# A change to a kernel

A Trainium2 kernel in raw Bass for eight cores. Each change is traced through the code before it is run; then its result is given, and at the end why.

## The inputs

From the reference program:

~~~python
D_MODEL = 1024
BATCH = 1
SEQ = 1024
DEPTH = 1
CHUNK = 64
Q_BLOCK = 128
HEAD_DIM = 64
NORM_EPS = 1e-6
DA_HEADS = 4
DA_QK_WIDTH = DA_HEADS * 2 * HEAD_DIM
DA_V_WIDTH = DA_HEADS * 2 * HEAD_DIM
SW_HEADS = 8
SW_KV_HEADS = 2
SW_WINDOW = 128
SW_PREV_CHUNKS = SW_WINDOW // CHUNK - 1
SW_Q_WIDTH = SW_HEADS * HEAD_DIM
SW_KV_WIDTH = SW_KV_HEADS * HEAD_DIM
SSM_INNER = D_MODEL
SSM_HEAD_DIM = 64
SSM_HEADS = SSM_INNER // SSM_HEAD_DIM
SSM_GROUPS = 2
SSM_STATE = 128
SSM_CONV = 4
SSM_CONV_DIM = SSM_INNER + 2 * SSM_GROUPS * SSM_STATE
MLP_HIDDEN = 4 * D_MODEL
N_BRANCHES = 3
IN_SPLITS = (DA_QK_WIDTH, DA_QK_WIDTH, DA_V_WIDTH,
             SW_Q_WIDTH, SW_KV_WIDTH, SW_KV_WIDTH,
             SSM_INNER, SSM_CONV_DIM, SSM_HEADS,
             N_BRANCHES * D_MODEL)
D_IN_PROJ = sum(IN_SPLITS)
BRANCH_WIDTHS = (DA_V_WIDTH, SW_Q_WIDTH, SSM_INNER)
BRANCH_IN = sum(BRANCH_WIDTHS)
N_ALIBI_HEADS = SW_HEADS + DA_HEADS
SW_SLOPES = ALIBI_SLOPES[:SW_HEADS]
~~~

The reference program's inputs, by name, type and shape, before any split over the cores:

~~~text
x: float32 [1, 1024, 1024]
c: float32 [1, 1024]
ada_w: float32 [1, 1024, 6144]
ada_b: float32 [1, 6144]
norm_mix_g: float32 [1, 1024]
w_in: float32 [1, 1024, 7952]
da_lambda_q1: float32 [1, 64]
da_lambda_k1: float32 [1, 64]
da_lambda_q2: float32 [1, 64]
da_lambda_k2: float32 [1, 64]
da_subln_g: float32 [1, 128]
sw_sinks: float32 [1, 8]
ssm_conv_w: float32 [1, 4, 1536]
ssm_conv_b: float32 [1, 1536]
ssm_dt_bias: float32 [1, 16]
ssm_A_log: float32 [1, 16]
ssm_D: float32 [1, 16]
ssm_norm_g: float32 [1, 1024]
w_branch: float32 [1, 2048, 1024]
w_out: float32 [1, 1024, 1024]
norm_mlp_g: float32 [1, 1024]
w_mlp1: float32 [1, 1024, 4096]
w_mlp2: float32 [1, 4096, 1024]
final_norm_g: float32 [1024]
~~~

## The kernel

This version passes the check below. Parts that the changes do not touch are left out, as marked.

~~~python
from contextlib import ExitStack
import numpy as np
import concourse.bass as bass
from concourse import mybir
F32 = mybir.dt.float32
F32R = mybir.dt.float32r
ALU = mybir.AluOpType
ACT = mybir.ActivationFunctionType
AX = mybir.AxisListType
CORES = 8
P = 128
T = 1024
D = 1024
KT = D // P
NB = T // P
OWN = T - P
HALF = 512
EPS = 1e-6
HD = 64
# ... lines 20 to 25 left out
TAPS = 4
# ... lines 27 to 31 left out
JOB_UNITS = ([("conv0", ["conv0"]), ("conv1", ["conv1"]), ("conv2", ["conv2"]), ("conv3", ["conv3"])]
# ... lines 33 to 37 left out
             + [job for i, g in enumerate(("c0", "c1", "b0"))
# ... lines 39 to 44 left out
             + [("branch_b0", ["branch_b00", "branch_b01"]), ("turn_da", []), ("branch_b1", ["branch_b10", "branch_b11"])]
# ... lines 46 to 51 left out
JOBS = [name for name, _ in JOB_UNITS]
JOB = {name: j for j, name in enumerate(JOBS)}
UNITS = [u for _, us in JOB_UNITS for u in us]
_at = UNITS.index("out00")
UNITS[_at:_at + 8] = [f"out{h}{2 * part + i}" for part in range(2) for h in range(2) for i in range(2)]
UNIT = {u: n for n, u in enumerate(UNITS)}
UNITS_OF = {name: [UNIT[u] for u in us] for name, us in JOB_UNITS}
LAST_UNIT = {}
for _j, _name in enumerate(JOBS):
    LAST_UNIT[_name] = max([UNIT[u] for _, us in JOB_UNITS[:_j + 1] for u in us])
N_UNITS = len(UNITS)
RAW = 4
MORE_RAW = 6
RAW_STAGES = [(0, RAW), ((UNIT["gate_a00"] + RAW) // RAW * RAW, RAW + 3)]
RAW_STAGES.append((RAW_STAGES[1][0] + 2 * RAW_STAGES[1][1], RAW + MORE_RAW))
RAW_SLOT, RAW_LOAD = [], []
for _n in range(N_UNITS):
    _from, _count = [stage for stage in RAW_STAGES if stage[0] <= _n][-1]
# ... lines 70 to 75 stand in the diff
MIX_PIECES = 2 * KT
MIX_BUFFERS = 8
MIX_GROUPS = 4
ADA_AFTER = {"conv1": 4, "conv2": 2, "conv3": 3, "conv4": 2, "conv5": 3, "conv6": 2, "conv7": 2, "C": 2, "conv8": 2, "conv9": 2,
             "k0": 2, "gate_c0": 2, "k1": 2, "gate_c1": 2}
MODS = 6 * KT
def lo_on_pool(n):
    if n < 2:
        return False
    if UNIT["branch_c00"] <= n < UNIT["up00"]:
        return False
    return n < UNIT["gate_c00"] or n % 3 == 0
# ... lines 88 to 94 stand in the diff
C_CONV = C_ADAB + MODS
CONV_BLOCKS = 12
C_D = C_CONV + CONV_BLOCKS * (TAPS + 1)
C_SUBLN = C_D + HEADS
C_DTB = C_SUBLN + 1
C_ALOG = C_DTB + HEADS
C_SINK = C_ALOG + HEADS
C_VALID = C_SINK + SW_HEADS
# ... lines 103 to 114 left out
def build(nc, x_in, x_own_in, mix_in, ada_in, w_in, dt_in, par_in, con_in, da_tab, sw_tab, lam_in, fin_in, out):
    with ExitStack() as ctx:
        def sb(name, shape, dt=F32):
            return ctx.enter_context(nc.sbuf_tensor(name, shape, dt))
        h_hi = sb("h_hi", [P, KT, T], F32R)
        h_lo = sb("h_lo", [P, KT, T], F32R)
        raw = sb("raw", [P, RAW, D])
        w_hi = sb("w_hi", [P, SPLIT, D], F32R)
        w_lo = sb("w_lo", [P, SPLIT, D], F32R)
# ... lines 124 to 130 left out
        bias = sb("bias", [P, T])
# ... lines 132 to 143 left out
        a_da = sb("a_da", [P, 1])
# ... lines 145 to 152 left out
        swm = sb("swm", [P, 6, SW_HEADS])
        sums = sb("sums", [P, 8])
        id_ = con[:, K_ID:K_ID + P]
        tri = con[:, K_TRI:K_TRI + P]
        low = con[:, K_LOW:K_LOW + P]
        sum_parts = con[0:2 * HEADS, K_SUM:K_SUM + HEADS]
        group_rows = con[:, K_SEL:K_SEL + 1]
        c_sb = par[:, C_C:C_C + KT]
# ... lines 161 to 166 stand in the diff
        softmax_map = [ring[:, 0], maps[:, 0], maps[:, 1], maps[:, 2]]
        branch_gate = {"c": gates[:, 0], "b": gates[:, 1], "a": gates[:, 2]}
        maps_turned = [ybuf, swb, bias, xtok]
        acc = [ctx.enter_context(nc.psum_tensor(f"acc{i}", [P, T], F32)) for i in range(2)]
        tr = ctx.enter_context(nc.psum_tensor("tr", [P, T], F32))
        st = ctx.enter_context(nc.psum_tensor("st", [P, T], F32))
        st0, ms = st[:, 0:HALF], st[:, HALF:T]
        mix_columns = ms[:, 3 * P:3 * P + 2 * KT]
        mod_columns = ms[:, 2 * P:2 * P + MODS]
        rstd = maps[:, 0, :]
        mix_buffers = [swb[:], bias[:], raw[:, 2], raw[:, 3]] + [ring[:, n] for n in range(ADA_RING)]
        S = {}
        for name in """par_in con_in lam_in wdt_in x_in0 x_in1 x_in2 x_in3 x_in4 x_in5 x_in6 x_in7
# ... lines 180 to 182 left out
            hi_ready lo_pool lo_dve unit_done v_done turn_done acc_free0 acc_free1
# ... lines 184 to 191 left out
            o_hi_c o_hi_b o_hi_a merged merged_turned merged_hi merged_lo
            x1_ready x1_sq x1_ms x1_root x1_norm x1_turned x2_full x2_full_dve x2_hi x2_lo
            hid_ready hid_turned hid_hi hid_lo f_ready f_sq f_ms f_root f_gained f_inverted f_out f_out_act""".split():
            S[name] = ctx.enter_context(nc.semaphore(name))
        x_in_s = [S[f"x_in{n}"] for n in range(KT)]
        mix_s = [S[f"mix_in{n}"] for n in range(MIX_BUFFERS)]
        raw_s = [S[f"raw_in{n}"] for n in range(RAW + MORE_RAW)]
        ada_s = [S[f"ada_in{n}"] for n in range(ADA_RING)]
# ... lines 200 to 205 stand in the diff
            return raw_s[RAW_SLOT[n]], 16 * RAW_LOAD[n]
        def lo_ready(n):
            return (S["lo_pool"] if lo_on_pool(n) else S["lo_dve"]), LO_COUNT[n]
        def job_done(name):
            if name in ("v0", "v2"):
                return S["v_done"], int(name[1]) // 2 + 1
            if UNITS_OF[name]:
                return S["unit_done"], LAST_UNIT[name] + 1
            return S["turn_done"], 1 + sum(not UNITS_OF[j] and j[0] != "v" for j in JOBS[:JOB[name]])
        def freed(name):
            return acc_free[JOB[name] % 2], JOB[name] // 2 + 1
        def result(name):
            return acc[JOB[name] % 2]
        def own_tokens(ap, k):
            return ap[:, k, OWN:T]
        def o_tile(ap, j):
# ... lines 222 to 230 left out
        def _(sp):
            def mix_piece(q):
                if q >= MIX_BUFFERS:
                    sp.wait_ge(S["mix_fed"], q - MIX_BUFFERS + 1)
                sp.dma_start(mix_buffers[q % MIX_BUFFERS], mix_in[q]).then_inc(mix_s[q % MIX_BUFFERS], 16)
            def ada_piece(p):
                slot = p % ADA_RING
                if p < ADA_RING:
                    sp.wait_ge(S["mix_fed"], MIX_PIECES - ADA_RING + p + 1)
                elif slot == ADA_PIECES - 1:
                    sp.wait_ge(S["ada_cols"], p // ADA_PIECES)
                else:
                    sp.wait_ge(S["ada_step"], p - ADA_RING + 2)
                sp.dma_start(ring[:, slot, :], ada_in[p]).then_inc(ada_s[slot], 16)
            sp.dma_start(par[:], par_in).then_inc(S["par_in"], 16)
            for k in range(KT):
                sp.dma_start(area[:, k, :], x_in[k]).then_inc(x_in_s[k], 16)
            sp.dma_start(con[:], con_in).then_inc(S["con_in"], 16)
            sp.dma_start(ybuf[:, 0:4 * HD], lam_in).then_inc(S["lam_in"], 16)
            sp.dma_start(ybuf[:, HALF:HALF + KT * HEADS], dt_in).then_inc(S["wdt_in"], 16)
            for q in range(MIX_PIECES):
                if q in (0, 4):
                    sp.dma_start(raw_unit(q // 4), w_in[q // 4]).then_inc(raw_loaded(q // 4)[0], 16)
                mix_piece(q)
            for n in (2, 3):
                sp.wait_ge(S["mix_fed"], MIX_PIECES - MIX_BUFFERS + n + 1)
                sp.dma_start(raw_unit(n), w_in[n]).then_inc(raw_loaded(n)[0], 16)
            sp.wait_ge(S["x_scaled"], KT)
            sp.dma_start(maps[:, 0:2, :].rearrange("p a t -> p (a t)"), sw_tab).then_inc(S["sw_tab_in"], 16)
# ... lines 260 to 266 stand in the diff
                                 (S["da_turned"], 2), (S["da_turned"], 3))[RAW_SLOT[n] - RAW])
                sp.dma_start(raw_unit(n), w_in[n]).then_inc(raw_loaded(n)[0], 16)
                for _ in range(due.get(n, 0)):
                    ada_piece(piece)
                    piece += 1
            sp.wait_ge(S["f_out"], 1)
            sp.dma_start(out[:, HALF:T], area[:, 3, HALF:T]).then_inc(S["out_saved"], 16)
            sp.wait_ge(S["out_saved"], 32)
# ... lines 275 to 290 stand in the diff
                    pe.wait_ge(*freed(JOBS[JOB[name] - 2]))
            def columns_job(name, where, moving_ready=None, ks=range(KT)):
                if ks[0] == 0:
                    buffer_free(name)
                for i, n in enumerate(UNITS_OF[name]):
                    split_ready(n)
                    at, start, stop = where(i)
                    pieces = [(c, min(c + HALF, stop)) for c in range(start, stop, HALF)]
                    for k in ks:
                        if moving_ready is not None:
                            moving_ready(k)
                        w = slice(k * P, (k + 1) * P)
                        for t, (wt, h) in enumerate(((w_hi, h_hi), (w_hi, h_lo), (w_lo, h_hi))):
                            for a, z in pieces:
                                mm = pe.matmul(result(name)[:, at + a - start:at + z - start], wt[:, n % SPLIT, w], h[:, k, a:z],
                                               start=k == 0 and t == 0, stop=k == KT - 1 and t == 2)
                    if ks[-1] == KT - 1:
                        mm.then_inc(S["unit_done"], 1)
            def rows_job(name, tile_of, first=0, tile_ready=None, part=None):
                units = UNITS_OF[name]
                if part is None or part[0] == 0:
                    buffer_free(name)
                for i in part or range(len(units)):
                    n = units[i]
                    split_ready(n)
                    for kk in range(2):
                        k = first + 2 * i + kk
                        if tile_ready is not None:
                            tile_ready(k)
                        w = slice(kk * HALF, (kk + 1) * HALF)
# ... lines 321 to 326 stand in the diff
                for j in range(4):
                    at = HALF + j * P
                    mm = pe.matmul(dst[:, j:j + 1], ring[:, ADA_RING - 1, at:at + P], ones[:, 0:1], start=True, stop=True)
                mm.then_inc(S["ada_cols"], 1)
            def ada_rest(n):
                section, half = ADA_SUMS[n]
                at = section * KT + half * 4
                ada_columns(n, mod_columns[:, at:at + 4])
            def mix_rows(j):
                for t in range(2):
                    q, at = 2 * j + t, (j % 2) * 2 * P + t * P
                    pe.wait_ge(mix_s[q % MIX_BUFFERS], 16 * (q // MIX_BUFFERS) + 16)
                    for k in range(KT):
                        g = 32 * (k % MIX_GROUPS)
                        mm = pe.matmul(st[g:g + 32, at:at + P], c_sb[:, k:k + 1].to_broadcast([P, 32]),
# ... lines 342 to 344 left out
            def mix_turn(j):
# ... lines 346 to 348 left out
                for t in range(2):
                    at = (j % 4) * 2 * P + t * P
                    mm = pe.matmul(mix_columns[:, t * KT + j:t * KT + j + 1], xtok[:, at:at + P], group_rows, start=True, stop=True)
# ... lines 352 to 370 left out
            def turn(i):
                pe.wait_ge(*freed(f"conv{i}"))
# ... lines 373 to 377 left out
            def state(i):
# ... lines 379 to 385 left out
                for c in range(NB - 1):
                    blk = slice(c * P, (c + 1) * P)
                    mm = pe.matmul(st[:, (i % 4) * P:(i % 4 + 1) * P], area[:, btok[g], blk], area[:, xd[i % 2], blk],
# ... lines 389 to 392 left out
            def dt_window(ks):
# ... lines 394 to 396 left out
                for k in ks:
                    for t, x in enumerate((h_hi, h_lo)):
# ... lines 399 to 435 left out
            rows_job("z0", own_tokens)
# ... lines 437 to 444 left out
            rows_job("z1", own_tokens)
# ... lines 446 to 461 left out
            rows_job("swq", own_tokens)
            turn(9)
            state(6)
            buffer_free("swkv")
            for n in UNITS_OF["swkv"]:
                split_ready(n)
            for c in range(2):
                for k in range(KT):
                    n, w = UNITS_OF["swkv"][k // 4], slice((k % 4) * 2 * P, (k % 4 + 1) * 2 * P)
                    for t, (x, wt) in enumerate(((h_hi, w_hi), (h_hi, w_lo), (h_lo, w_hi))):
                        mm = pe.matmul(result("swkv")[:, c * 2 * P:(c + 1) * 2 * P], x[:, k, OWN - P + c * P:OWN + c * P],
                                       wt[:, n % SPLIT, w], start=k == 0 and t == 0, stop=k == KT - 1 and t == 2)
            mm.then_inc(S["unit_done"], 2)
            rows_job("q", own_tokens)
            state(7)
            ada_rest(5)
            def turn_job(name, tiles, src):
                buffer_free(name)
                for j in range(tiles):
                    mm = pe.transpose(result(name)[:, j * P:(j + 1) * P], src[:, j * P:(j + 1) * P], id_)
                mm.then_inc(S["turn_done"], 1)
            def spread_sums(g):
# ... lines 484 to 508 left out
            buffer_free("turn_swqk")
            pe.wait_ge(*freed("swq"))
            pe.wait_ge(*freed("swkv"))
            for j in range(6):
                src = qda[:, j * P:(j + 1) * P] if j < 4 else area[:, 1, j * P:(j + 1) * P]
                mm = pe.transpose(result("turn_swqk")[:, j * P:(j + 1) * P], src, id_)
# ... lines 515 to 517 left out
            pe.wait_ge(*freed("q"))
# ... lines 519 to 525 left out
            rows_job("gate_c0", own_tokens)
# ... lines 527 to 529 left out
            rows_job("gate_c1", own_tokens)
# ... lines 531 to 535 left out
            def sw_scores(r):
                pe.wait_ge(*freed("turn_swqk"))
# ... lines 538 to 551 left out
            def sw_attend(r):
                pe.wait_ge(S["sw_turned_sb"], r + 1)
                pe.wait_ge(S["sw_biased"], 2)
                for i in range(4):
                    g, j = i // 2, 2 * r + i % 2
                    s = 2 * j + g
                    for c in range(2):
                        at = HALF + (2 + c) * P + g * HD
                        mm = pe.matmul(st0[:, s * HD:(s + 1) * HD], area[:, 6 + r, (2 * i + c) * P:(2 * i + c + 1) * P],
                                       swb[:, at:at + HD], start=c == 0, stop=c == 1)
                mm.then_inc(S["sw_out"], 1)
            def da_scores(h):
                pe.wait_ge(*freed("turn_q"))
                pe.wait_ge(*freed(f"k{h}"))
                for m, psum in enumerate((st, tr)):
# ... lines 567 to 578 left out
            def values(j):
                name, first = f"v{j}", j % 2 == 0
                units = UNITS_OF["v1" if j < 2 else "v3"]
                buffer_free(name)
                for c in range(2):
                    blk = slice((2 * j + c) * P, (2 * j + c + 1) * P)
                    for k in range(KT):
                        n = units[k // 2]
                        if first and c == 0 and k % 2 == 0:
                            split_ready(n)
                        w = slice((k % 2) * HALF, (k % 2 + 1) * HALF)
                        for t, (x, wt) in enumerate(((h_hi, w_hi), (h_hi, w_lo), (h_lo, w_hi))):
                            mm = pe.matmul(result(name)[:, c * HALF:(c + 1) * HALF], x[:, k, blk], wt[:, n % SPLIT, w],
                                           start=k == 0 and t == 0, stop=k == KT - 1 and t == 2)
                        if not first and c == 1 and k % 2:
                            mm.then_inc(S["unit_done"], 1)
                if first:
                    mm.then_inc(S["v_done"], 1)
            def spread_job(name, at):
                buffer_free(name)
                for k in range(KT):
                    mm = pe.matmul(result(name)[:, k * P:(k + 1) * P], mod[:, at + k:at + k + 1].to_broadcast([P, P]), id_,
                                   start=True, stop=True)
                mm.then_inc(S["turn_done"], 1)
# ... lines 603 to 610 left out
            def da_attend(h):
                pe.wait_ge(S["da_turned_sb"], h + 1)
                pe.wait_ge(S["biased"], 2 * DA_HEADS - 1)
                pe.wait_ge(*freed("v2"))
                pe.wait_ge(*freed("v3"))
                wt = maps_turned[h]
                for j in range(NB):
                    at = (j % 2) * HALF + h * P
                    mm = pe.matmul(st0[:, h * P:(h + 1) * P], wt[:, j * P:(j + 1) * P], area[:, 4 + j // 2, at:at + P],
                                   start=j == 0, stop=j == NB - 1)
                mm.then_inc(S["pv_done"], 1)
            def both(hi, lo, count):
                pe.wait_ge(S[hi], count)
                pe.wait_ge(S[lo], count)
            rows_job("gate_b0", own_tokens)
# ... lines 626 to 638 left out
            rows_job("gate_b1", own_tokens)
# ... lines 640 to 645 left out
            rows_job("gate_a0", own_tokens, part=range(0, 2))
            da_turn(0)
            rows_job("gate_a0", own_tokens, part=range(2, 4))
            da_scores(3)
            rows_job("gate_a1", own_tokens, part=range(0, 1))
            da_attend(0)
            rows_job("gate_a1", own_tokens, part=range(1, 2))
            da_turn(1)
            rows_job("gate_a1", own_tokens, part=range(2, 3))
            da_attend(1)
            da_turn(2)
            rows_job("gate_a1", own_tokens, part=range(3, 4))
            da_attend(2)
            da_turn(3)
            pe.wait_ge(*freed("turn_y"))
            rows_job("branch_c0", o_tile, 8, part=range(0, 1))
            da_attend(3)
            rows_job("branch_c0", o_tile, 8, part=range(1, 4))
            rows_job("branch_c1", o_tile, 8)
            pe.wait_ge(*freed("turn_sw"))
            rows_job("branch_b0", o_tile, 4)
            pe.wait_ge(S["o_ready"], 1)
# ... lines 668 to 675 stand in the diff
                    mm = pe.transpose(tr[:, j * P:(j + 1) * P], area[:, 3, j * P:(j + 1) * P], id_)
                mm.then_inc(S["merged_turned"], 1)
            def merged_ready(k):
                pe.wait_ge(S["merged_lo"], k // 4 + 1)
            merged_turn(0)
            spread_job("rows_mix", 16)
            rows_job("out0", merged_tile, 0, merged_ready, range(0, 2))
            merged_turn(1)
            rows_job("out1", merged_tile, 0, merged_ready, range(0, 2))
            rows_job("out0", merged_tile, 0, merged_ready, range(2, 4))
            rows_job("out1", merged_tile, 0, merged_ready, range(2, 4))
            spread_job("rows_mlp", 40)
            buffer_free("turn_x1")
            for j in range(KT):
                pe.wait_ge(S["x1_norm"], j // 4 + 1)
                mm = pe.transpose(result("turn_x1")[:, j * P:(j + 1) * P], area[:, 4, j * P:(j + 1) * P], id_)
# ... lines 692 to 695 left out
            def hidden_turn(j):
# ... lines 697 to 700 left out
                elif j == 0:
                    pe.wait_ge(S["da_turned_sb"], DA_HEADS)
                for i in range(4):
                    at = (j % 2) * HALF + i * P
                    mm = pe.transpose(tr[:, at:at + P], ring[:, 0, at:at + P], id_)
                mm.then_inc(S["hid_turned"], 1)
            for j in range(8):
                rows_job(f"up{j}", x1_tile, 0, x1_ready if j == 0 else None)
# ... lines 709 to 711 left out
                if k == 8:
                    hidden_turn(7)
                if k % 4 == 0:
                    both("hid_hi", "hid_lo", k // 4 + 1)
            rows_job("down0", hidden_tile, 0, hidden_ready)
            rows_job("down1", hidden_tile)
        @block.scalar
        def _(act):
# ... lines 720 to 732 stand in the diff
                act.wait_ge(*job_done(name))
                act.activation(dst, result(name)[:, 0:width], func).then_inc(freed(name)[0], 1)
            def root(dst, src, width, signal):
                act.activation(dst, src, ACT.Sqrt, bias=eps[:, 0:1], scale=1.0 / width).then_inc(signal, 1)
            act.wait_ge(S["ready"], 2)
            act.activation(sums[:, 0:1], eps[:, 0:1], ACT.Sqrt).then_inc(S["root_loaded"], 1)
            def root_of_sum(dst, second, squared, first_ready, signal):
                act.wait_ge(*squared)
                act.wait_ge(*first_ready)
                act.activation(dst, second, ACT.Sqrt, bias=sums[:, 2:3], scale=1.0 / D).then_inc(signal, 1)
# ... lines 743 to 747 left out
            def mix_taken(j):
# ... lines 749 to 751 left out
                act.activation(xtok[:, (j % 4) * 2 * P:(j % 4 + 1) * 2 * P], st[:, (j % 2) * 2 * P:(j % 2 + 1) * 2 * P], ACT.Copy
                               ).then_inc(S["mix_rows"], 1)
            def next_hi():
                hi(split[0])
                split[0] += 1
# ... lines 757 to 761 left out
            for n in range(2):
                half = slice(n * HALF, (n + 1) * HALF)
                act.wait_ge(S["root_spread"], n + 1)
                act.activation(rstd[:, half], tr[:, half], ACT.Copy).then_inc(S["rstd_ready"], 1)
            def window_hi(k):
                act.wait_ge(S["x_scaled"], k + 1)
                act.activation(h_hi[:, k, :], area[:, k, :], ACT.Identity, bias=mod[:, k:k + 1]).then_inc(S["h_hi_ready"], 1)
# ... lines 769 to 777 left out
            def conv_par(i, n):
                at = C_CONV + i * (TAPS + 1) + n
                return par[:, at:at + 1]
            def tap(i):
# ... lines 782 to 788 left out
                act.activation(area[:, i % 2, :], result(name)[:], ACT.Identity, bias=conv_par(i, 4), scale=conv_par(i, 3)
# ... lines 790 to 800 left out
            def own_b(g):
                act.wait_ge(*freed(f"conv{g}"))
                act.activation(b_own[:, g * P:(g + 1) * P], area[:, g, OWN:T], ACT.Silu).then_inc(S["b_own_ready"], 1)
            def save_state(g):
                act.wait_ge(S["state_done"], 4 * g + 4)
                act.activation(ssm_state[:, g * HALF:(g + 1) * HALF], st0, ACT.Copy).then_inc(S["state_saved"], 1)
# ... lines 807 to 809 left out
            act.activation(area[0:2 * HEADS, 4, :], tr[0:2 * HEADS, :], ACT.Copy).then_inc(S["dt_saved"], 1)
# ... lines 811 to 813 left out
            act.activation(dtm[:, 2, :], dtm[:, 1, :], ACT.Exp, scale=-1.0)
# ... lines 815 to 840 left out
            for g in range(GROUPS):
                act.activation(c_own[:, g * P:(g + 1) * P], result("C")[:, g * CW + TAPS:(g + 1) * CW], ACT.Identity,
                               bias=conv_par(10 + g, 4), scale=conv_par(10 + g, 3)).then_inc(S["c_tapped"], 1)
# ... lines 844 to 847 left out
            act.wait_ge(*freed("C"))
# ... lines 849 to 851 left out
            take("swq", qda[:], HALF, ACT.Copy)
# ... lines 853 to 855 left out
            rows = result("swkv")[:, 0:HALF].rearrange("p (c a) -> p c a", c=2)
            blocks_of = lambda ap: ap.rearrange("p (c a) -> p c a", c=2)
            act.activation(blocks_of(area[:, 1, HALF:HALF + 2 * P]), rows[:, :, 0:P], ACT.Copy)
            act.activation(blocks_of(swb[:, HALF + 2 * P:T]), rows[:, :, P:2 * P], ACT.Copy).then_inc(freed("swkv")[0], 1)
            take("q", area[:, 1, 0:HALF], HALF, ACT.Copy)
            save_state(1)
            def decay_within(g):
                act.wait_ge(S["l_masked"], g + 1)
                for r in range(GH):
                    h = g * GH + r
                    tile = area[:, 4 + g, r * P:(r + 1) * P]
                    last = act.activation(tile, tile, ACT.Exp, bias=dtm[:, 6, HEADS + h:HEADS + h + 1])
                last.then_inc(S["l_exp"], 1)
            decay_within(0)
            take("turn_swqk", swb[:, 0:HALF + 2 * P], HALF + 2 * P, ACT.Copy)
            take("k0", area[:, 0, :], T, ACT.Copy)
            decay_within(1)
            take("turn_q", qda[:], HALF, ACT.Copy)
# ... lines 874 to 876 left out
            take("k1", area[:, 1, :], T, ACT.Copy)
            gate("c", 1)
            take("k2", area[:, 2, :], T, ACT.Copy)
# ... lines 880 to 887 left out
            act.dma_start(bias[:], da_tab[0]).then_inc(S["da_tab_in"], 16)
            take("k3", area[:, 3, :], T, ACT.Copy)
            def sw_exp(r):
                act.wait_ge(S["sw_negmax"], r + 1)
                for i in range(4):
                    s = 4 * r + i
                    p = maps[:, r, i * 2 * P:(i + 1) * 2 * P]
                    act.activation(p, p, ACT.Exp, bias=swm[:, 1, s:s + 1], scale=SCALE, accum_out=swm[:, 3, s:s + 1])
                act.activation(swm[:, 4, 4 * r:4 * r + 4], swm[:, 2, 4 * r:4 * r + 4], ACT.Exp).then_inc(S["sw_exped"], 1)
            def sw_piece(r):
                act.wait_ge(S["sw_turned"], r + 1)
                act.activation(area[:, 6 + r, :], tr[:], ACT.Copy).then_inc(S["sw_turned_sb"], 1)
            def turned_y():
                act.wait_ge(*job_done("turn_y"))
                for j in range(8):
                    act.activation(o_tile(h_hi, 8 + j), result("turn_y")[:, j * P:(j + 1) * P], ACT.Identity,
                                   scale=par[:, C_GSSM + j:C_GSSM + j + 1]).then_inc(S["o_hi_c"], 1)
            def turned_sw():
                act.wait_ge(*job_done("turn_sw"))
                act.activation(h_hi[:, 2:4, 0:2 * P], result("turn_sw")[:, 0:HALF].rearrange("p (a c) -> p a c", a=2), ACT.Copy
                               ).then_inc(S["o_hi_b"], 1)
            def da_exp(h):
                for m in range(2):
# ... lines 911 to 913 left out
                    act.activation(p, p, ACT.Exp, bias=mx[:, col:col + 1], accum_out=sm[:, m:m + 1]).then_inc(S["exped"], 1)
                if h + 1 < DA_HEADS:
                    act.dma_start(bias[:], da_tab[h + 1]).then_inc(S["da_tab_in"], 16)
            def values(j):
                take(f"v{j}", area[:, 4 + j, :], T, ACT.Copy)
            def turned_map(h):
                act.wait_ge(S["da_turned"], h + 1)
                act.activation(maps_turned[h][:], tr[:], ACT.Copy).then_inc(S["da_turned_sb"], 1)
# ... lines 922 to 929 left out
            act.activation(swb[:, 0:HALF], st0, ACT.Copy).then_inc(S["sw_copied"], 1)
# ... lines 931 to 951 left out
            act.wait_ge(S["o_clipped"], 2)
            act.activation(bias[:, 0:HALF], xtok[:, 0:HALF], ACT.Square).then_inc(S["o_sq"], 1)
            act.activation(bias[:, HALF:T], xtok[:, HALF:T], ACT.Square, scale=2.0 ** -30).then_inc(S["o_sq"], 1)
            hi_to("branch_c0")
            hi_to("branch_c1", 2)
            act.wait_ge(S["o_root"], 1)
            root(rms[:, 1, 0:DA_HEADS], rms[:, 0, 0:DA_HEADS], P, S["o_rooted"])
            hi_to("branch_c1")
# ... lines 960 to 967 stand in the diff
                tiles, cols = slice(4 * h, 4 * h + 4), slice(h * HALF, (h + 1) * HALF)
                act.wait_ge(S["merged_turned"], h + 1)
                act.activation(h_hi[:, tiles, 2 * P:3 * P], four(tr[:, cols]), ACT.Copy).then_inc(S["merged_hi"], 1)
                if h == 0:
                    take("rows_mix", gate_mix_rows, T, ACT.Copy)
                    hi_to("out0", 1)
            act.wait_ge(S["merged"], 2)
            act.dma_start(ring[:, 1, :], fin_in).then_inc(S["fin_in"], 16)
            for h in range(2):
# ... lines 977 to 979 left out
                act.activation(bias[:, cols], residual_rows[:, cols], ACT.Square, accum_out=sums[:, 6 + h:7 + h]).then_inc(S["x1_sq"], 1)
            root_of_sum(sums[:, 3:4], sums[:, 7:8], (S["x1_sq"], 2), (S["x1_ms"], 1), S["x1_root"])
            hi_to("out1")
            take("rows_mlp", gate_mlp_rows, T, ACT.Copy)
            def x2_hi(n):
                act.wait_ge(*((S["x2_full_dve"], 1), freed("turn_x1"), (S["x2_full"], 1), (S["x2_full"], 2))[n])
                act.activation(h_hi[:, 2 * n:2 * n + 2, 3 * P:4 * P],
                               area[:, 5, n * 2 * P:(n + 1) * 2 * P].rearrange("p (a c) -> p a c", a=2), ACT.Copy
                               ).then_inc(S["x2_hi"], 1)
            for n in range(2):
                x2_hi(n)
                act.wait_ge(S["x1_turned"], 2)
                for k in (4 + 2 * n, 5 + 2 * n):
                    blk = slice(k * P, (k + 1) * P)
                    step = act.activation(area[:, 5, blk], result("turn_x1")[:, blk], ACT.Identity, bias=mod[:, 24 + k:25 + k],
                                          scale=a_mlp[:, k:k + 1])
# ... lines 996 to 998 left out
            def hidden_hi(j):
                act.wait_ge(S["hid_turned"], j + 1)
                act.activation(h_hi[:, j, HALF:T], tr[:, (j % 2) * HALF:(j % 2 + 1) * HALF], ACT.Copy).then_inc(S["hid_hi"], 1)
# ... lines 1002 to 1010 left out
            for h in range(2):
                cols = slice(h * HALF, (h + 1) * HALF)
                act.wait_ge(S["f_ready"], h + 1)
                act.activation(bias[:, cols], residual_rows[:, cols], ACT.Square, accum_out=sums[:, h:h + 1]).then_inc(S["f_sq"], 1)
# ... lines 1015 to 1017 left out
            act.activation(first, first, ACT.Identity, scale=sums[:, 4:5]).then_inc(S["f_out_act"], 1)
            act.wait_ge(S["f_out_act"], 1)
            act.dma_start(out[:, 0:HALF], first).then_inc(S["out_saved"], 16)
        @block.vector
        def _(dve):
            own = Steps(dve, S["dve_own"])
            tt, stt, ts = dve.tensor_tensor, dve.scalar_tensor_tensor, dve.tensor_scalar
            split = [0]
# ... lines 1026 to 1038 stand in the diff
            dve.memset(eps[:], EPS).then_inc(S["ready"], 1)
            dve.wait_ge(S["par_in"], 16)
            own.mark(ts(a_da[:], par[:, C_SUBLN:C_SUBLN + 1], DA_OUT, None, ALU.mult))
            own.mark(ts(negsink[:], par[:, C_SINK:C_SINK + SW_HEADS], -1.0, None, ALU.mult))
            for k in range(KT):
                dve.wait_ge(S["sq_ready"], k + 1)
                if k == 0:
                    dve.tensor_copy(maps[:, 2, :], maps[:, 0, :]).then_inc(S["sq_used"], 1)
# ... lines 1047 to 1053 left out
            tt(w_dt[:, :, 1, :], raw_dt, w_dt[:, :, 0, :].bitcast(F32), ALU.subtract).then_inc(S["wdt_split"], 1)
# ... lines 1055 to 1062 left out
            def ada_sum(piece, loaded, i, before, start=0):
# ... lines 1064 to 1067 left out
                else:
                    dve.wait_ge(S["ada_sum"], summed[0])
                    stt(out=first, in0=first, scalar=c_sb[:, 2 * i:2 * i + 1], in1=before[:, HALF:T],
                        op0=ALU.mult, op1=ALU.add).then_inc(S["ada_step"], 1)
                dve.wait_ge(S["ada_step"], summed[0] + 1)
                stt(out=second, in0=second, scalar=c_sb[:, 2 * i + 1:2 * i + 2], in1=first, op0=ALU.mult, op1=ALU.add
# ... lines 1074 to 1083 left out
            def mix_gain(j):
                tiles = lambda ap: ap.rearrange("p (a b) -> p a b", a=2)[:, :, j:j + 1]
                dve.wait_ge(S["mix_cols"], j + 1)
                tt(tiles(mod[:, 0:2 * KT]), tiles(mix_columns), tiles(par[:, C_ADAB:C_ADAB + 2 * KT]), ALU.add
                   ).then_inc(S["mix_taken"], 1)
                dve.wait_ge(S["mix_taken"], j + 1)
                stt(out=a_mix[:, j:j + 1], in0=mod[:, KT + j:KT + j + 1], scalar=1.0, in1=par[:, C_GMIX + j:C_GMIX + j + 1],
                    op0=ALU.add, op1=ALU.mult).then_inc(S["mix_gain"], 1)
            def x_scaled(k):
                dve.wait_ge(S["mix_gain"], k + 1)
                stt(out=area[:, k, :], in0=area[:, k, :], scalar=a_mix[:, k:k + 1], in1=rstd, op0=ALU.mult, op1=ALU.mult
                    ).then_inc(S["x_scaled"], 1)
            def h_low(k):
                dve.wait_ge(S["h_hi_ready"], k + 1)
                stt(out=h_lo[:, k, :], in0=area[:, k, :], scalar=mod[:, k:k + 1], in1=h_hi[:, k, :].bitcast(F32),
                    op0=ALU.add, op1=ALU.subtract).then_inc(S["h_low"], 1)
# ... lines 1100 to 1111 left out
            split[0] = 2
# ... lines 1113 to 1117 left out
            def conv_par(i, n):
                at = C_CONV + i * (TAPS + 1) + n
                return par[:, at:at + 1]
            def conv(i):
                name = f"conv{i}"
                psum, dst = result(name), area[:, i % 2, :]
# ... lines 1124 to 1128 left out
                for s in range(1, TAPS):
                    step = stt(out=dst[:, s:T], in0=psum[:, 0:T - s], scalar=conv_par(i, TAPS - 1 - s), in1=dst[:, s:T],
# ... lines 1131 to 1134 left out
                step.then_inc(freed(name)[0], 1)
# ... lines 1136 to 1151 left out
            stt(out=dtm[:, 1, :], in0=dtm[:, 3, :], scalar=-1.0, in1=dtm[:, 3, :], op0=ALU.mult, op1=ALU.max
                ).then_inc(S["dt_abs"], 1)
            dve.wait_ge(S["lam_exps"], 1)
            own.mark(tt(lam[:, 4:5], lam[:, 3:4], lam[:, 2:3], ALU.subtract))
# ... lines 1156 to 1168 left out
            for odd in (13, 11, 9, 7, 5, 3):
                own.settle()
                own.mark(stt(out=q_, in0=q_, scalar=1.0 / odd, in1=s2, op0=ALU.add, op1=ALU.mult))
            own.settle()
            own.mark(stt(out=q_, in0=q_, scalar=1.0, in1=s_, op0=ALU.add, op1=ALU.mult))
            own.mark(ts(dtm[:, 3, :], dtm[:, 3, :], 0.0, None, ALU.max))
            own.settle()
            own.mark(stt(out=q_, in0=q_, scalar=2.0, in1=dtm[:, 3, :], op0=ALU.mult, op1=ALU.add))
# ... lines 1177 to 1180 left out
            stt(out=heads(dtm[:, 0, :]), in0=heads(dt_), scalar=-1.0, in1=exp_a[:].unsqueeze(1).to_broadcast([P, NB, HEADS]),
# ... lines 1182 to 1204 left out
            c_psum = of(result("C")[:, 0:GROUPS * CW], CW)
# ... lines 1206 to 1209 left out
            for s in range(1, TAPS):
                for g in range(GROUPS):
                    dst = c_own[:, g * P:(g + 1) * P]
                    step = stt(out=dst, in0=c_psum[:, g, TAPS - s:CW - s], scalar=conv_par(10 + g, TAPS - 1 - s), in1=dst,
# ... lines 1214 to 1218 left out
            step.then_inc(freed("C")[0], 1)
# ... lines 1220 to 1279 left out
            def sw_soften(r):
# ... lines 1281 to 1287 left out
                own.mark(stt(out=swm[:, 1, now], in0=swm[:, 0, now], scalar=-SCALE, in1=negsink[:, now], op0=ALU.mult,
                             op1=ALU.min))
                own.settle()
                tt(swm[:, 2, now], swm[:, 1, now], negsink[:, now], ALU.subtract).then_inc(S["sw_negmax"], 1)
# ... lines 1292 to 1305 left out
            own.mark(stt(out=a_mlp[:], in0=mod[:, 32:40], scalar=1.0, in1=par[:, C_GMLP:C_GMLP + 8], op0=ALU.add, op1=ALU.mult))
# ... lines 1307 to 1310 left out
            def turned_y():
                for j in range(8):
                    dve.wait_ge(S["o_hi_c"], 4 * (j // 4) + 4)
                    step = stt(out=o_tile(h_lo, 8 + j), in0=result("turn_y")[:, j * P:(j + 1) * P],
                               scalar=par[:, C_GSSM + j:C_GSSM + j + 1], in1=o_tile(h_hi, 8 + j).bitcast(F32),
                               op0=ALU.mult, op1=ALU.subtract)
                step.then_inc(freed("turn_y")[0], 1)
            pairs = lambda ap: ap.rearrange("p (a c) -> p a c", a=2)
            def turned_sw():
                dve.wait_ge(S["o_hi_b"], 1)
                tt(h_lo[:, 2:4, 0:2 * P], pairs(result("turn_sw")[:, 0:HALF]), h_hi[:, 2:4, 0:2 * P].bitcast(F32), ALU.subtract
                   ).then_inc(freed("turn_sw")[0], 1)
            def da_bias(h, m):
# ... lines 1324 to 1326 left out
                dve.tensor_tensor_reduce(p, (st, tr)[m][:], bias[:], SCALE, NEG, ALU.add, ALU.max, mxp[:, col:col + 1]
# ... lines 1328 to 1334 left out
            def da_weigh(h, biased=False):
# ... lines 1336 to 1342 left out
                stt(out=softmax_map[h], in0=softmax_map[h], scalar=rc[:, 0:1], in1=xtok[:], op0=ALU.mult, op1=ALU.add
                    ).then_inc(S["weighted"], 1)
                dve.wait_ge(S["weighted"], h + 1)
            def gated(b, h):
# ... lines 1347 to 1349 left out
                if b != "c":
                    lo_to(name, len(UNITS_OF[name]) - 1)
                dve.wait_ge(*job_done(name))
                tt(gate, result(name)[:, 0:HALF], gate, ALU.mult).then_inc(freed(name)[0], 1)
                dve.wait_ge(*freed(name))
# ... lines 1355 to 1383 left out
            own.mark(dve.tensor_reduce(rms[:, 0:2, 0:DA_HEADS], bias[:].rearrange("p (a h e) -> p a h e", a=2, e=P), AX.X, ALU.add))
# ... lines 1385 to 1391 left out
            own.mark(stt(out=fac, in0=big, scalar=2.0 ** -30, in1=few, op0=ALU.mult, op1=ALU.add))
# ... lines 1393 to 1398 left out
            gated("c", 0)
            lo_to("branch_c1", 1)
            dve.wait_ge(S["o_rooted"], 1)
            own.mark(dve.reciprocal(big, sq2))
            own.settle()
            own.mark(tt(fac, fac, big, ALU.mult))
            own.settle()
            tt(of(tight, P), of(wide, P), fac.unsqueeze(2).to_broadcast([P, DA_HEADS, P]), ALU.mult).then_inc(S["o_ready"], 1)
# ... lines 1407 to 1415 stand in the diff
            four = lambda ap: ap.rearrange("p (a c) -> p a c", a=4)
            for h in range(2):
                tiles, cols = slice(4 * h, 4 * h + 4), slice(h * HALF, (h + 1) * HALF)
                dve.wait_ge(S["merged_hi"], h + 1)
                tt(h_lo[:, tiles, 2 * P:3 * P], four(tr[:, cols]), h_hi[:, tiles, 2 * P:3 * P].bitcast(F32), ALU.subtract
                   ).then_inc(S["merged_lo"], 1)
                if h == 0:
                    lo_to("branch_a1")
            def residual(name, h, gate_rows, spare, signal):
                cols = slice(h * HALF, (h + 1) * HALF)
                dve.wait_ge(*job_done(name))
                tt(spare[:, cols], result(name)[:, 0:HALF], gate_rows[:, cols], ALU.mult).then_inc(freed(name)[0], 1)
                dve.wait_ge(*freed(name))
                tt(residual_rows[:, cols], residual_rows[:, cols], spare[:, cols], ALU.add).then_inc(signal, 1)
            dve.wait_ge(*freed("rows_mix"))
# ... lines 1431 to 1446 left out
            for k in range(4):
                blk = slice(k * P, (k + 1) * P)
                step = ts(area[:, 5, blk], result("turn_x1")[:, blk], a_mlp[:, k:k + 1], mod[:, 24 + k:25 + k], ALU.mult, ALU.add)
                if k % 2:
                    step.then_inc(S["x2_full_dve"] if k == 1 else freed("turn_x1")[0], 1)
            for n in range(4):
                tiles = slice(2 * n, 2 * n + 2)
# ... lines 1454 to 1456 left out
                tt(h_lo[:, tiles, 3 * P:4 * P], pairs(area[:, 5, n * 2 * P:(n + 1) * 2 * P]),
                   h_hi[:, tiles, 3 * P:4 * P].bitcast(F32), ALU.subtract).then_inc(S["x2_lo"], 1)
            def hidden_lo(j):
                dve.wait_ge(S["hid_hi"], j + 1)
                tt(h_lo[:, j, HALF:T], tr[:, (j % 2) * HALF:(j % 2 + 1) * HALF], h_hi[:, j, HALF:T].bitcast(F32), ALU.subtract
                   ).then_inc(S["hid_lo"], 1)
            for j in range(8):
                name, cols = f"up{j}", slice((j % 2) * HALF, (j % 2 + 1) * HALF)
                lo_to(name)
                dve.wait_ge(*freed(name))
# ... lines 1467 to 1471 left out
            dve.wait_ge(*freed("rows_mlp"))
# ... lines 1473 to 1484 left out
            stt(out=area[:, 3, HALF:T], in0=residual_rows[:, HALF:T], scalar=sums[:, 4:5], in1=ring[:, 1, HALF:T],
# ... lines 1486 to 1494 left out
def shape_constants(core):
# ... lines 1496 to 1509 left out
    for i, head in enumerate(SW_ORDER):
# ... lines 1511 to 1518 left out
def kernel(**inputs):
# ... lines 1520 to 1525 left out
    at = 3 * HALF
    sw_q, sw_kv = w[:, at:at + 512], w[:, at + 512:at + 768]
    at += 768
    z, xs = w[:, at:at + 1024], w[:, at + 1024:at + 2048]
    bs, cs = w[:, at + 2048:at + 2304], w[:, at + 2304:at + 2560]
    at += 2560
    w_dt = w[:, at:at + HEADS]
    gates = dict(zip("abc", (w[:, at + HEADS + D * i:at + HEADS + D * (i + 1)] for i in range(3))))
# ... lines 1534 to 1537 left out
    def put(name, parts):
        for i, part in enumerate(parts):
# ... lines 1540 to 1555 left out
    for j, part in enumerate(halves(a["w_mlp1"][0])):
# ... lines 1557 to 1576 left out
    for core in range(CORES):
# ... lines 1578 to 1595 left out
~~~

## The check

Each version is built for the chip and then run in the instruction-level simulator with its race detector on. The run must end, and the outputs must be finite and agree with the reference within bounds. A version can fail by a data race, a semaphore race, a deadlock, NaN or inf, wrong values, a read of memory that it has not written, or a refusal by the build. The simulator fills memory that was never written with NaN and refuses most reads of bytes that still belong to an earlier tile.

## Change 1, to the kernel above

~~~diff
--- before.py
+++ after.py
@@ -70,6 +70,9 @@
     RAW_SLOT.append((_n - _from) % _count)
     RAW_LOAD.append(RAW_SLOT.count(RAW_SLOT[-1]))
 SPLIT = 5
+WHOLE = [UNIT[u] for name, us in JOB_UNITS if name in ("branch_a0", "branch_a1") for u in us]
+SPLIT_UNITS = [n for n in range(N_UNITS) if n not in WHOLE]
+SPLIT_COUNT = [sum(m not in WHOLE for m in range(n + 1)) for n in range(N_UNITS)]
 ADA_SUMS = [(s, h) for s in range(2, 6) for h in range(2)]
 ADA_PIECES = 4
 ADA_RING = 4
@@ -88,7 +91,7 @@
 LO_COUNT = []
 _c = {True: 0, False: 0}
 for _n in range(N_UNITS):
-    _c[lo_on_pool(_n)] += 1
+    _c[lo_on_pool(_n)] += _n not in WHOLE
     LO_COUNT.append(_c[lo_on_pool(_n)])
 C_GMIX, C_GMLP, C_GSSM = 0, 8, 16
 C_ADAB = 24
@@ -161,6 +164,7 @@
         valid = par[:, C_VALID:C_VALID + NB]
         dtm = maps[:, 2, :].rearrange("p (n x) -> p n x", n=8)
         ssm_state = bias
+        a_tiles = bias[:, 0:HALF]
         tok, xd, btok = (2, 3), (4, 5), (6, 7)
         raw_units = [raw[:, n] for n in range(RAW)] + [area[:, 0], area[:, 1], area[:, 2], swb[:], maps[:, 0], maps[:, 1]]
         residual_rows, gate_mix_rows, gate_mlp_rows = area[:, 6, :], area[:, 7, :], ybuf[:]
@@ -200,6 +204,8 @@
         acc_free = [S["acc_free0"], S["acc_free1"]]
         def raw_before(n):
             return next((m for m in range(n - 1, -1, -1) if RAW_SLOT[m] == RAW_SLOT[n]), None)
+        def split_slot(n):
+            return (SPLIT_COUNT[n] - 1) % SPLIT
         def raw_unit(n):
             return raw_units[RAW_SLOT[n]]
         def raw_loaded(n):
@@ -260,7 +266,9 @@
             piece = 0
             due = {LAST_UNIT[name] + RAW + SPLIT - 1: count for name, count in ADA_AFTER.items()}
             for n in range(RAW, N_UNITS):
-                if raw_before(n) is not None:
+                if raw_before(n) in WHOLE:
+                    sp.wait_ge(S["unit_done"], raw_before(n) + 1)
+                elif raw_before(n) is not None:
                     sp.wait_ge(*lo_ready(raw_before(n)))
                 else:
                     sp.wait_ge(*((S["scored"], 2), (S["scored"], 4), (S["scored"], 6), (S["pv_done"], 2),
@@ -275,16 +283,16 @@
         @block.gpsimd
         def _(pool):
             def lo(n):
-                pool.wait_ge(S["hi_ready"], n + 1)
-                pool.tensor_tensor(w_lo[:, n % SPLIT], raw_unit(n), w_hi[:, n % SPLIT].bitcast(F32), ALU.subtract
+                pool.wait_ge(S["hi_ready"], SPLIT_COUNT[n])
+                pool.tensor_tensor(w_lo[:, split_slot(n)], raw_unit(n), w_hi[:, split_slot(n)].bitcast(F32), ALU.subtract
                                    ).then_inc(S["lo_pool"], 1)
             for n in range(2, N_UNITS):
-                if lo_on_pool(n):
+                if lo_on_pool(n) and n not in WHOLE:
                     lo(n)
         @block.tensor
         def _(pe):
             def split_ready(n):
-                pe.wait_ge(S["hi_ready"], n + 1)
+                pe.wait_ge(S["hi_ready"], SPLIT_COUNT[n])
                 pe.wait_ge(*lo_ready(n))
             def buffer_free(name):
                 if JOB[name] >= 2:
@@ -321,6 +329,16 @@
                         for t, (x, wt) in enumerate(((h_hi, w_hi), (h_hi, w_lo), (h_lo, w_hi))):
                             mm = pe.matmul(result(name)[:, 0:HALF], tile_of(x, k), wt[:, n % SPLIT, w],
                                            start=i == 0 and kk == 0 and t == 0, stop=n == units[-1] and kk == 1 and t == 2)
+                    mm.then_inc(S["unit_done"], 1)
+            def whole_rows_job(name, tiles):
+                units = UNITS_OF[name]
+                buffer_free(name)
+                for i, n in enumerate(units):
+                    pe.wait_ge(*raw_loaded(n))
+                    for kk in range(2):
+                        k = 2 * i + kk
+                        mm = pe.matmul(result(name)[:, 0:HALF], tiles[:, k * P:(k + 1) * P], raw_unit(n)[:, kk * HALF:(kk + 1) * HALF],
+                                       start=k == 0, stop=n == units[-1] and kk == 1)
                     mm.then_inc(S["unit_done"], 1)
             def ada_columns(n, dst):
                 pe.wait_ge(S["ada_sum"], ADA_PIECES * (n + 1))
@@ -668,8 +686,8 @@
             turn_job("turn_da", 4, xtok)
             rows_job("branch_b1", o_tile, 4)
             pe.wait_ge(*freed("turn_da"))
-            rows_job("branch_a0", o_tile, 0)
-            rows_job("branch_a1", o_tile, 0)
+            whole_rows_job("branch_a0", a_tiles)
+            whole_rows_job("branch_a1", a_tiles)
             def merged_turn(h):
                 pe.wait_ge(S["merged"], h + 1)
                 for j in range(4 * h, 4 * h + 4):
@@ -720,13 +738,14 @@
             split = [0]
             def hi(n):
                 act.wait_ge(*raw_loaded(n))
-                if n >= SPLIT:
-                    act.wait_ge(S["unit_done"], n - SPLIT + 1)
-                act.activation(w_hi[:, n % SPLIT], raw_unit(n), ACT.Copy).then_inc(S["hi_ready"], 1)
+                if SPLIT_COUNT[n] > SPLIT:
+                    act.wait_ge(S["unit_done"], SPLIT_UNITS[SPLIT_COUNT[n] - SPLIT - 1] + 1)
+                act.activation(w_hi[:, split_slot(n)], raw_unit(n), ACT.Copy).then_inc(S["hi_ready"], 1)
             def hi_to(name, done=None):
                 stop = LAST_UNIT[name] + 1 if done is None else UNITS_OF[name][0] + done
                 while split[0] < min(stop + SPLIT - 1, N_UNITS):
-                    hi(split[0])
+                    if split[0] not in WHOLE:
+                        hi(split[0])
                     split[0] += 1
             def take(name, dst, width, func):
                 hi_to(name)
@@ -960,8 +979,8 @@
             act.dma_start(residual_rows, x_own_in).then_inc(S["x_own_in"], 16)
             hi_to("branch_b0", 1)
             act.wait_ge(*job_done("turn_da"))
-            act.activation(h_hi[:, 0:2, 0:2 * P], result("turn_da")[:, 0:HALF].rearrange("p (a c) -> p a c", a=2), ACT.Identity,
-                           scale=a_da[:, 0:1]).then_inc(S["o_hi_a"], 1)
+            act.activation(a_tiles, result("turn_da")[:, 0:HALF], ACT.Identity, scale=a_da[:, 0:1]
+                           ).then_inc(freed("turn_da")[0], 1)
             hi_to("branch_a1")
             four = lambda ap: ap.rearrange("p (a c) -> p a c", a=4)
             for h in range(2):
@@ -1026,13 +1045,13 @@
             last = (NB - 1) * HEADS
             of = lambda ap, n: ap.rearrange("p (a b) -> p a b", b=n)
             def lo(n):
-                dve.wait_ge(S["hi_ready"], n + 1)
-                tt(w_lo[:, n % SPLIT], raw_unit(n), w_hi[:, n % SPLIT].bitcast(F32), ALU.subtract
+                dve.wait_ge(S["hi_ready"], SPLIT_COUNT[n])
+                tt(w_lo[:, split_slot(n)], raw_unit(n), w_hi[:, split_slot(n)].bitcast(F32), ALU.subtract
                    ).then_inc(S["lo_dve"], 1)
             def lo_to(name, done=None):
                 stop = min((LAST_UNIT[name] + 1 if done is None else UNITS_OF[name][0] + done) + SPLIT - 1, N_UNITS)
                 for n in range(split[0], stop):
-                    if not lo_on_pool(n):
+                    if not lo_on_pool(n) and n not in WHOLE:
                         lo(n)
                 split[0] = max(split[0], stop)
             dve.memset(ones[:], 1.0).then_inc(S["ready"], 1)
@@ -1407,9 +1426,6 @@
             lo_to("branch_c1", 3)
             gated("c", 1)
             gated("b", 0)
-            dve.wait_ge(S["o_hi_a"], 1)
-            stt(out=h_lo[:, 0:2, 0:2 * P], in0=pairs(result("turn_da")[:, 0:HALF]), scalar=a_da[:, 0:1],
-                in1=h_hi[:, 0:2, 0:2 * P].bitcast(F32), op0=ALU.mult, op1=ALU.subtract).then_inc(freed("turn_da")[0], 1)
             gated("b", 1)
             gated("a", 0)
             gated("a", 1)
~~~

### Trace

1. Inventory, in diff order.
- Constants: `WHOLE` (units of branch_a0 and branch_a1), `SPLIT_UNITS`, `SPLIT_COUNT`; `LO_COUNT` skips `WHOLE`.
- `a_tiles = bias[:, 0:HALF]`, an F32 view, no new space.
- `split_slot(n)` = `(SPLIT_COUNT[n] - 1) % SPLIT`.
- SP: reload of a raw slot last held by a `WHOLE` unit waits on `unit_done`.
- Pool, ACT and DVE splitting: `w_hi`/`w_lo` indexed by `split_slot(n)`; `hi_ready` thresholds become `SPLIT_COUNT[n]`; `WHOLE` skipped.
- PE: `split_ready` threshold changes; `whole_rows_job` added and called for branch_a0/a1.
- ACT: turn_da goes to `a_tiles` and signals `freed("turn_da")`, no more `o_hi_a`.
- DVE: the `o_hi_a` wait and the `h_lo` write for turn_da are removed.

2. Size of `WHOLE`. `whole_rows_job` walks `k = 2 * i + kk` over `tiles[:, k * P:(k + 1) * P]` with 512 columns, so k runs 0..3 and each job has two units. The branch_b jobs print as two units each, with the same 512 input width. So `WHOLE` has four units. The job list after branch_b1 is left out, but PE runs branch_b1, branch_a0, branch_a1, out0 in that order. Let n0 be the unit number of out00; then the `WHOLE` units are taken as n0-4..n0-1.

3. New matmul operands. `a_tiles` is F32 [128,128] stationary, `raw_unit(n)` F32 [128,512] moving, output 512 fp32, one bank. Both come from SBUF and are of the same dtype, and the kernel already multiplies F32 operands such as `ring` and `ones`. `start=k == 0` opens the group once, and stop falls on the last unit. Legal as printed.

4. Is `a_tiles` free when ACT writes it? The last printed user of `bias` is the ACT Square into `bias[:, 0:HALF]`, read by the DVE `tensor_reduce(rms..., bias...)`. DVE's `o_ready` increment follows that reduce through `own.settle()`; PE waits `S["o_ready"], 1` before `turn_job("turn_da", ...)`; ACT waits `job_done("turn_da")`. The chain orders the write. The next printed writer of `bias` is the Square for `x1_sq`, behind `act.wait_ge(S["merged"], 2)`, which follows branch_a1. PE reads `a_tiles` after `pe.wait_ge(*freed("turn_da"))`, now incremented by the ACT write itself. Ordered on both sides.

5. Does the changed incrementer of `acc_free` mix counts? turn_da starts only after `buffer_free`, which waits for the job two earlier, and branch_a0, of the same parity, waits for turn_da. The increments on one semaphore therefore alternate strictly between engines without ambiguity. The removed DVE block took only its own wait and its own increment; `o_hi_a` has no other printed waiter.

6. Raw slots. The `WHOLE` units are read by PE under `raw_loaded(n)`, and SP reloads after `S["unit_done"], raw_before(n) + 1`. PE increments `unit_done` at the end of each unit. With ten slots in the last stage, the first such reload is n0+6, while ACT's next needs are n0..n0+4, loaded behind branch_b or earlier units. No cycle appears there.

7. Writers of the split slots. Before the `WHOLE` units `SPLIT_COUNT[n] = n + 1`, so `split_slot(n) = n % 5`. From n0 on `SPLIT_COUNT[n] = n - 3`, so `split_slot(n) = (n - 4) % 5 = (n + 1) % 5`. With n0 = 100 as an example, out00 is written to slot 1, out01 to slot 2, unit 104 to slot 0. `hi`, both `lo` functions and the `w_hi` reads inside them agree.

8. Do the PE readers follow? `rows_job` stands as context in the diff: `tile_of(x, k), wt[:, n % SPLIT, w]`. It is not changed. For n = 100 PE reads slot 0, while out00 lies in slot 1. Slot 0 there holds the split unit before, branch_b11 (n = 95). The same offset applies to every later unit, in the out, up and down jobs, all of which use `rows_job`. The `columns_job`, swkv and `values` uses come before `WHOLE` and are unaffected.

9. What orders that wrong slot? The next writer of slot 0 is hi(104): `SPLIT_COUNT[104]` = 101, so ACT waits `unit_done` for `SPLIT_UNITS[95]`, which is unit 95, branch_b11, plus its raw load. ACT reaches it in `hi_to("out0", 1)`, with stop = 100 + 1 + 4 = 105, after taking rows_mix. PE, after `spread_job("rows_mix", 16)`, goes straight into out0 units 100 and 101: `split_ready(100)` waits `hi_ready` at 97 and lo of unit 100, and `merged_ready` waits `merged_lo` at 1. None of these waits covers hi(104), which is the 101st `hi_ready` increment; and hi(104) waits for nothing that out00's matmuls signal, which would be `unit_done` = 101. So ACT's write of `w_hi[:, 0]` and PE's reads of `w_hi[:, 0]` for unit 100 are unordered. The DVE lo(104) write into `w_lo[:, 0]` follows hi(104).

10. A middle trip, n = 110. PE reads slot 0; hi(114) writes slot (115) % 5 = 0 and waits only for unit 109 (`unit_done` 110). Again PE working on unit 110 can meet the rewrite. The engines run independently and synchronise only through semaphores, as the Trainium skill's big-picture page states, so nothing else supplies the order. Near the end no later unit rewrites the slot, and there the reads are simply of stale weights.

11. Weighing. Two consequences of the unchanged `n % SPLIT` in `rows_job` exist: wrong weights from out00 on, seen only when outputs are compared, and unordered accesses to `w_hi` and `w_lo`, seen by the race detector while the run goes on. The slot holds old finite weights, so no NaN and no unwritten read is expected, and all waits can be met. The race is met first, at out00 against hi of the fourth unit after it; wrong values remain the fallback. The forecast is a data race.

Verdict before the run: it fails with a data race (chance of passing: 2 in 100).

### Result

The version failed with a data race.

~~~text
RaceCondition: Single-core race (core 0)
READ(w_hi) without proper synchronization with prior op WRITE(w_hi) which is Activation instruction #240, but this READ is only synchronized with Activation instructions through #238.
Prior Instruction I-4090 : ACT Activation wait:S[unit_done]>=78 out=[dt.float32r@w_hi_set+2048:[[5120, 128], [1, 1024]]] in=[dt.float32@raw_set+2048:[[4096, 128], [1, 1024]], 0, 1, 0] func=ActivationFunctionType.Copy  update:S[hi_ready]++1
Current Instruction I-2845 :  PE Matmult wait:S[merged_lo]>=1 out=[dt.float32@acc0_set:[[1024, 128], [1, 512]]] in=[dt.float32r@w_hi_set+2048:[[5120, 128], [1, 512]], dt.float32r@h_hi_set+256:[[8192, 128], [1, 128]]] start_tensor_calc=True stop_tensor_calc=False tile_size=(128, 128) tile_position=(0, 0) 
~~~

## Trying a fix

Steps 8 and 9 found it. The PE read (`merged_lo` >= 1, offset 2048, slot 2) is out00, unit 82, through `n % SPLIT`; ACT's write, `unit_done` >= 78, is hi(86). `rows_job` must index by `split_slot(n)`; the other `n % SPLIT` readers precede `WHOLE`.

~~~diff
--- before.py
+++ after.py
@@ -328,5 +328,5 @@
                         w = slice(kk * HALF, (kk + 1) * HALF)
                         for t, (x, wt) in enumerate(((h_hi, w_hi), (h_hi, w_lo), (h_lo, w_hi))):
-                            mm = pe.matmul(result(name)[:, 0:HALF], tile_of(x, k), wt[:, n % SPLIT, w],
+                            mm = pe.matmul(result(name)[:, 0:HALF], tile_of(x, k), wt[:, split_slot(n), w],
                                            start=i == 0 and kk == 0 and t == 0, stop=n == units[-1] and kk == 1 and t == 2)
                     mm.then_inc(S["unit_done"], 1)
~~~

Unit 82 then reads slot 78 % 5 = 3, which hi(82) filled as the 79th `hi_ready` increment; the next writer, hi(87), waits for `unit_done` 83. Later units follow the same arithmetic, and earlier units keep their slots. The patch adds no space or count. What remains is a fault hidden so far, such as another use of a raw slot or of `bias` in left-out lines while PE still reads it, which seems unlikely. Chance of passing: 88 in 100.

The patched version passed the check.

The run confirms the one-line cure: `rows_job` reads the slot that `hi` and `lo` filled. The patched version was not run on a chip. No order or wait is added, and nothing of the change is given up. That the other readers precede `WHOLE` rests on left-out parts of the job list. `columns_job`, swkv and `values` still print `n % SPLIT`; they need `split_slot(n)` if a skipped unit ever comes before them.

## Why change 1 failed

The rule comes from the code: for each unit, the reader and the writers of a ring must arrive at the same slot. Two formulas may differ where they give the same number, as `n % SPLIT` and `split_slot(n)` do before `WHOLE`. In the passing kernel all used `n % SPLIT`, so `split_ready` and the `unit_done` wait guarded the same slot.

A chip would be harmed: on any timing the slot read for out00 holds the weights of branch_b11, of the fourth unit after out00 or a mixture. This is not run on a chip.

The trace in hindsight. Steps 8 and 9 decided it. The example n0 = 100 differs from the likely 82, but the relations used there carry over.

Step 6 is false, likely, in "loaded behind branch_b or earlier units": with the last raw stage starting at 74, as unit 86 in raw slot 2 fits, units 82 and 83 take slots 8 and 9. Neither slot has an earlier holder, so their loads go through the `else` branch.

Steps 2, 4 and 5 rested partly on left-out lines; the patched version's pass supports their conclusions. Step 5's "alternate strictly between engines" is too strong: conv0 and conv2 share one `acc_free` and DVE frees both. What `buffer_free` gives is one job at a time on each buffer, and that is enough for the counts. The wrong weights named in step 11 are gone from the patched version too, as the slots now agree.

To carry over. When a change renumbers the slots of a ring because some units skip it, search for every use of the old index, readers as well as writers, and try the first unit after the skipped ones with real numbers.
